# A change to a kernel

A Trainium2 kernel in raw Bass. Each change is traced through the code before it is run; then its result is given, and at the end why.

## The inputs

From the reference program:

~~~python
D_MODEL = 1024
BATCH = 1
SEQ = 1024
DEPTH = 1
DEC_BATCH = 8
DEC_SEQ = 4
PAST_LEN = 1024
PAGE_SIZE = 128
D_MIX = D_MODEL
MLA_HEADS = 8
QK_NOPE_DIM = 64
QK_ROPE_DIM = 32
QK_HEAD_DIM = QK_NOPE_DIM + QK_ROPE_DIM
V_HEAD_DIM = 64
Q_LORA_RANK = 256
KV_LORA_RANK = 128
MLA_WIDTH = MLA_HEADS * V_HEAD_DIM
RET_HEADS = 8
RET_DK = 64
RET_DV = 64
RET_WIDTH = RET_HEADS * RET_DV
RET_CHUNK = 128
ROPE_THETA = 10000.0
QUERY_BLOCK = 128
IN_SIZES = (Q_LORA_RANK, KV_LORA_RANK, QK_ROPE_DIM, RET_HEADS * RET_DK, RET_HEADS * RET_DK, RET_HEADS * RET_DV, RET_WIDTH)
D_IN = sum(IN_SIZES)
PEER_KEYS = 128
PEER_EXPERTS = PEER_KEYS * PEER_KEYS
PEER_HEADS = 8
PEER_QDIM = 256
PEER_TOPK = 16
PEER_BLOCK = 256
EPS = 1e-6
kernel_name = "hymba_mla_retnet_peer_step"
_drawn_inputs = setup_inputs
def setup_inputs(seed: int = 0) -> dict:
    key = jax.random.key(seed)
    ks = jax.random.split(key, 24)
    n_pages = PAST_LEN // PAGE_SIZE
    n_used = DEC_BATCH * n_pages
    n_pool = n_used + n_used // 4
    def nrm(k, shape, scale):
        return jax.random.normal(k, shape, jnp.float32) * scale
    def gain(k, shape):
        return 1.0 + 0.02 * jax.random.normal(k, shape, jnp.float32)
    page_table = jax.random.permutation(ks[0], n_pool)[:n_used].reshape(DEC_BATCH, n_pages).astype(jnp.int32)
    return {
        'x_prompt': nrm(ks[1], (BATCH, SEQ, D_MODEL), 1.0),
        'x_sample': nrm(ks[2], (DEC_BATCH, DEC_SEQ, D_MODEL), 1.0),
        'cache_kv_latent': nrm(ks[3], (DEPTH, n_pool, PAGE_SIZE, KV_LORA_RANK), 1.0),
        'cache_k_rope': nrm(ks[4], (DEPTH, n_pool, PAGE_SIZE, QK_ROPE_DIM), 1.0),
        'state_ret': nrm(ks[5], (DEPTH, DEC_BATCH, RET_HEADS, RET_DK, RET_DV), 0.5),
        'page_table': page_table,
        'attn_norm_w': gain(ks[6], (DEPTH, D_MODEL)),
        'w_in': nrm(ks[7], (DEPTH, D_MODEL, D_IN), D_MODEL ** -0.5),
        'q_a_norm_w': gain(ks[8], (DEPTH, Q_LORA_RANK)),
        'w_uq': nrm(ks[9], (DEPTH, Q_LORA_RANK, MLA_HEADS * QK_HEAD_DIM), Q_LORA_RANK ** -0.5),
        'q_norm_w': gain(ks[10], (DEPTH, QK_HEAD_DIM)),
        'kv_a_norm_w': gain(ks[11], (DEPTH, KV_LORA_RANK)),
        'w_ukv': nrm(ks[12], (DEPTH, KV_LORA_RANK, MLA_HEADS * (QK_NOPE_DIM + V_HEAD_DIM)), KV_LORA_RANK ** -0.5),
        'k_norm_w': gain(ks[13], (DEPTH, QK_HEAD_DIM)),
        'ret_norm_w': gain(ks[14], (DEPTH, RET_WIDTH)),
        'w_o': nrm(ks[15], (DEPTH, D_MIX, D_MODEL), D_MIX ** -0.5),
        'ffn_norm_w': gain(ks[16], (DEPTH, D_MODEL)),
        'w_peer_q': nrm(ks[17], (DEPTH, D_MODEL, PEER_HEADS * PEER_QDIM), D_MODEL ** -0.5),
        'peer_sub_keys1': nrm(ks[18], (DEPTH, PEER_KEYS, PEER_QDIM // 2), (PEER_QDIM // 2) ** -0.5),
        'peer_sub_keys2': nrm(ks[19], (DEPTH, PEER_KEYS, PEER_QDIM // 2), (PEER_QDIM // 2) ** -0.5),
        'peer_u': nrm(ks[20], (DEPTH, PEER_EXPERTS, D_MODEL), D_MODEL ** -0.5),
        'peer_v': nrm(ks[21], (DEPTH, PEER_EXPERTS, D_MODEL), 0.3),
    }
def setup_inputs(seed=0):
    import zlib
    import numpy as np
    out = dict(_drawn_inputs(seed))
    spreads = {}
    factors = {'q_a_norm_w': 8.0,
     'q_norm_w': 7.205,
     'k_norm_w': 8.0,
     'ret_norm_w': 3.692,
     'ffn_norm_w': 2.708}
    for name, (base, spread) in spreads.items():
        noise = np.random.default_rng([zlib.crc32(name.encode()), seed]).standard_normal(out[name].shape)
        drawn = base * np.exp(spread * noise) if base else spread * noise
        out[name] = __import__('jax').numpy.asarray(drawn.astype(out[name].dtype))
    for name, factor in factors.items():
        out[name] = (out[name] * factor).astype(out[name].dtype)
    return out
~~~

## The kernel

This version passes the check below. Parts that the changes do not touch are left out, as marked.

~~~python
from contextlib import ExitStack
import concourse.bass as bass
from concourse import mybir
ALU = mybir.AluOpType
ACT = mybir.ActivationFunctionType
F32 = mybir.dt.float32
I32 = mybir.dt.int32
U32 = mybir.dt.uint32
AX_X = mybir.AxisListType.X
P = 128
D = 1024
DC = D // P
TILES = 8
ST = 32
SEQS, STEPS = 8, 4
PAGES = 8
H = 8
NOPE, ROPE = 64, 32
QK = NOPE + ROPE
QR, KVR = 256, 128
LAT = QR + KVR + ROPE
K = 16
SLOTS = H * K
GROUPS, GS = 4, 32
# ... lines 25 to 30 left out
EPS = 1e-6
SCALE = QK ** -0.5
# ... lines 33 to 35 left out
        self.eng, self.sem, self.n, self.last = eng, sem, 0, None
    def done(self, instruction):
        instruction.then_inc(self.sem, 1)
        self.n += 1
        self.last = (self.sem, self.n)
    def raises(self, instruction, sem, value):
        instruction.then_inc(sem, 1)
        self.last = (sem, value)
    def wait(self, behind=0):
        if self.last is None:
            return
        sem, value = self.last
        if behind:
            assert sem is self.sem
            if value > behind:
                self.eng.wait_ge(sem, value - behind)
        else:
            self.eng.wait_ge(sem, value)
# ... lines 54 to 59 left out
def over(ap, axis, shape):
    return ap.unsqueeze(axis).to_broadcast(shape)
def hybrid_decoder_step(nc, x_prompt, x_sample, cache_latent, cache_rope, state, page_table,
# ... lines 63 to 69 left out
    with ExitStack() as ctx:
        def sb(name, shape, dt=F32):
            return ctx.enter_context(nc.sbuf_tensor(name, shape, dt))
        def sem(name):
            return ctx.enter_context(nc.semaphore(name))
        ps = ctx.enter_context(nc.psum_tensor("ps", [P, 8, 512], F32))
        acc = ps[:, 0:2, :]
        def bank(i, n=P, w=512):
            return ps[0:n, 2 + i, 0:w]
        ident = sb("ident", [P, P])
# ... lines 80 to 82 left out
        k_wb = sb("k_wb", [P, QK])
# ... lines 84 to 91 left out
        ptab = sb("ptab", [1, SEQS * PAGES], I32)
# ... lines 93 to 97 left out
        mix = sb("mix", [P, D])
        ss = sb("ss", [P, 4])
        lat = sb("lat", [P, LAT])
        latn = sb("latn", [P, QR + KVR])
        latT = sb("latT", [P, 3, P])
# ... lines 103 to 105 left out
        rq = sb("rq", [P, 512])
        rk = sb("rk", [P, 512])
        rv = sb("rv", [P, 512])
        rg = sb("rg", [P, 512])
        th = sb("th", [P, 512])
        R = sb("R", [P, 4, 64])
        root_x = sb("root_x", [P, 72])
        root_y = sb("root_y", [P, 72])
        root_t = sb("root_t", [P, 72])
# ... lines 115 to 117 left out
        sums = sb("sums", [P, H])
        xn = sb("xn", [P, 2, D])
# ... lines 120 to 129 left out
        arena = sb("arena", [P, 4352])
        junk = arena[:, 3072:4096]
        junk_lat = arena[:, 4096:4352]
        qbuf = arena[:, 0:768].rearrange("p (h d) -> p h d", h=H)
# ... lines 134 to 161 left out
        h_cur = sb("h_cur", [P, D])
# ... lines 163 to 166 left out
        coefs = sb("coefs", [P, SLOTS])
        dec_in = table[:, :].rearrange("p (h i) -> p h i", h=H)
        uq = wbuf[:, N_IN % 2].rearrange("p c n -> p (c n)")[:, 0:2 * 768].rearrange("p (c n) -> p c n", c=2)
# ... lines 170 to 184 stand in the diff
        QPT = vflat[:, 2304:2560].rearrange("p (b h s) -> p b h s", b=SEQS, h=H)
        OL = vflat[:, 2560:2816].rearrange("p (h b s) -> p h b s", h=H, b=SEQS)
# ... lines 187 to 200 stand in the diff
        same_s = table[:, 576:584]
# ... lines 202 to 207 stand in the diff
        w_in_buf = [sem("w_even_in"), sem("w_odd_in")]
# ... lines 209 to 252 left out
        gate_in = sem("gate_in")
# ... lines 254 to 258 left out
        dot_done = sem("dot_done")
# ... lines 260 to 262 left out
        acc_set = sem("acc_set")
# ... lines 264 to 268 left out
        y_stored = sem("y_stored")
# ... lines 270 to 273 left out
        s_cnew_in = sem("s_cnew_in")
# ... lines 275 to 278 left out
        s_ql_ready = sem("s_ql_ready")
        s_cross_ps = sem("s_cross_ps")
        s_cross_taken = sem("s_cross_taken")
        s_vexp = sem("s_vexp")
# ... lines 283 to 290 stand in the diff
        kn_ps = sem("kn_ps")
# ... lines 292 to 303 stand in the diff
        s_oT = sem("s_oT")
        N_CONST = 16
        PROJECT = [3, 3, 3, 3, 3, 5]
        QKV = [4, 4, 4, 3]
        ATTEND = [4] * H + [5, 5]
        OUT = [5, 5, 5, 3]
        PEER = [[2, 2], [2, 2], [2, 1], [2, 2], [2, 2], [1, 2], [2, 2], [1, 2], [2, 2]]
        TURN_OVER = 4
        def sites():
            bounds = []
            for t in range(TILES + 1):
                at = (t - 1) * SLOTS + sum(sum(two) for two in PEER[TURN_OVER:])
                if t < TILES:
# ... lines 317 to 323 stand in the diff
                    at += n
                    bounds.append(max(at, 0))
            assert at == SLOTS * TILES, at
# ... lines 327 to 342 left out
        def _(sp):
            for dst, src in ((ident, eye), (attn_wc, attn_w), (qa_wc, qa_w),
# ... lines 345 to 350 left out
                sp.dma_start(dst[:], src).then_inc(const_in, 16)
            def load_tile(t):
                if t:
                    sp.wait_ge(h_moved, t)
# ... lines 355 to 370 left out
            def load_mask(t):
                sp.wait_ge(inner_ready, t + 1)
                sp.dma_start(table[:, 0:(t + 1) * P], mask_rows[:, (TILES - 1 - t) * P:TILES * P]).then_inc(mask_in, 16)
            def front(t):
# ... lines 375 to 382 left out
                sp.wait_ge(scores_ready, H * (t + 1))
                sp.dma_start(table[:], ffn_w.partition_broadcast(P)).then_inc(ffn_in, 16)
# ... lines 385 to 389 left out
            def store_y(t):
                sp.wait_ge(y_ready, t + 1)
                if t < TILES:
                    y = y_prompt[t * P:(t + 1) * P, :].rearrange("(a q) d -> q a d", a=4)
                    sp.dma_start(y, ybuf[:]).then_inc(y_stored, 16)
                else:
                    y = y_sample.rearrange("(m c) d -> c m d", c=4)
                    for c in range(4):
                        sp.dma_start(y[c], ybuf[32 * c:32 * c + 8]).then_inc(y_stored, 16)
            load_tile(0)
            for t in range(TILES):
# ... lines 401 to 434 stand in the diff
            store_y(TILES - 1)
            store_y(TILES)
            sp.wait_ge(y_stored, 16 * (TILES + 4))
            sp.wait_ge(lat_stored, 32 * (TILES + 1))
            sp.wait_ge(s_R_stored, 16 * 32)
            sp.wait_ge(R_stored, 16)
        @block.gpsimd
        def _(pool):
            pool.iota(iota16[:], [[1, K]], channel_multiplier=0, allow_small_or_imprecise_dtypes=True).then_inc(const_set, 1)
            pool.memset(Z[:], 0.0).then_inc(const_set, 1)
            def u_rows(t, k):
# ... lines 446 to 448 left out
                if i >= U_RING:
                    pool.wait_ge(dot_done, i - U_RING + 1)
                of = 1 if t == TILES else t % 2
# ... lines 452 to 455 left out
            def v_rows(t, g, j):
# ... lines 457 to 459 left out
                at = g * GS + (j if t == TILES else (j % 4) * 8 + j // 4)
# ... lines 461 to 477 left out
        def _(pe):
# ... lines 479 to 668 left out
            def prompt_front(t, slots):
# ... lines 670 to 673 left out
                    slots()
# ... lines 675 to 730 stand in the diff
                queries(t, n)
                pe.wait_ge(rg_ready, t + 1)
                pe.wait_ge(s_q_ready, 1)
# ... lines 734 to 742 stand in the diff
                                   start=True, stop=True)
                mm.then_inc(s_ql_ps, 1)
                slots()
                pe.wait_ge(s_ql_ready, 1)
# ... lines 747 to 757 left out
                for h in range(H):
# ... lines 759 to 764 left out
                    pe.matmul(ps[a:a + 64, 7, :], kd[0:n, h * 64:(h + 1) * 64],
# ... lines 766 to 775 stand in the diff
                mm.then_inc(piece_done, 1)
# ... lines 777 to 801 left out
        def _(act):
            own = Steps(act, act_s)
            def gelu(t, g):
                act.wait_ge(dot_done, t * SLOTS + (g + 1) * GS)
                at = slice(g * GS, (g + 1) * GS)
# ... lines 807 to 964 left out
            def prompt_front(t, slots):
# ... lines 966 to 973 left out
                for s in range(H + 2):
# ... lines 975 to 997 stand in the diff
                own.raises(q_squares(t, n), squares, 4 * t + 3)
# ... lines 999 to 1007 stand in the diff
# ... lines 1008 to 1016 left out
            act.activation(xn[:, 1, 512:1024], bank(1), ACT.Copy).then_inc(xn_spread, 1)
# ... lines 1018 to 1023 left out
        def _(dve):
            own = Steps(dve, vec)
            def do(instruction_of, *args, behind=0, **kwargs):
                own.wait(behind)
                own.done(instruction_of(*args, **kwargs))
# ... lines 1029 to 1036 stand in the diff
                    do(dve.tensor_tensor, z, y, y, ALU.mult)
                    do(dve.scalar_tensor_tensor, out=z, in0=z, scalar=-0.5, in1=x, op0=ALU.mult, op1=ALU.mult)
                    do(dve.scalar_tensor_tensor, out=y, in0=z, scalar=1.5, in1=y, op0=ALU.add, op1=ALU.mult)
            def make_coefs(t, g):
                at = slice(g * GS, (g + 1) * GS)
# ... lines 1042 to 1046 left out
            def expert_slots(done, upto):
                for i in range(done, upto):
# ... lines 1049 to 1053 left out
                    dve.tensor_tensor_reduce(u, u, xn[:, 1 if t == TILES else t % 2], 1.0, 0.0, ALU.mult, ALU.add,
                                             dots[:, k:k + 1]).then_inc(dot_done, 1)
            def hand_numbers(t, g):
                if t >= 2 and g == 0:
                    dve.wait_ge(v_done, SLOTS * (t - 1))
                at = slice(g * GS, (g + 1) * GS)
                do_signal(handed, group_no(t, g) + 1, dve.transpose, codesT[:, t % 2, at], codes[:, t % 2, at])
            def hand_sample():
# ... lines 1062 to 1064 left out
                for j in range(4):
                    of = slice(32 * j, 32 * j + 32)
# ... lines 1067 to 1070 left out
            def turned_copy(t, j, n, scale):
                dve.wait_ge(turned, 3 * t + j + 1)
                src, dst = bank(0).rearrange("p (c q) -> p c q", c=4)[:, :, 0:n], xT[:, 0:4, 0:n]
# ... lines 1074 to 1082 left out
            def rotate(dst, src, cos, sin, tmp, shape, signal=None):
                half = shape[-1] // 2
                do(dve.tensor_tensor, tmp, src, cos, ALU.mult)
                do(dve.tensor_tensor, dst[:, :, 0:half], src[:, :, half:], sin[:, :, 0:half], ALU.mult, behind=1)
                do(dve.tensor_tensor, dst[:, :, half:], src[:, :, 0:half], sin[:, :, half:], ALU.mult, behind=2)
                if signal:
                    do_signal(*signal, dve.tensor_tensor, dst, dst, tmp, ALU.add)
                else:
                    do(dve.tensor_tensor, dst, dst, tmp, ALU.add)
            def heads(ap, d=64):
                return ap.rearrange("p (h d) -> p h d", d=d)
            def half(ap, a):
                return ap.rearrange("p (r a) d -> p a r d", a=2)[:, a]
# ... lines 1096 to 1310 left out
            def sample_queries():
# ... lines 1312 to 1314 left out
                do(dve.tensor_reduce, ms8[0:n, 0:8], heads(sqq[0:n], QK), AX_X, ALU.add)
                do(dve.tensor_scalar, root_x[0:n, 0:8], ms8[0:n, 0:8], 1.0 / QK, EPS, ALU.mult, ALU.add)
# ... lines 1317 to 1338 stand in the diff
                for g, b in ((0, 0), (1, 5)):
                    src = heads(bank(b, n), P)[:, :, 0:n]
                    dmat = half(dec_in_s[0:n].rearrange("p (h i) -> p h i", h=H), g)
                    own.wait()
# ... lines 1343 to 1365 left out
                do_signal(o_taken, t + 1, dve.tensor_tensor, oret[0:n], bank(1, n), crossv[0:n], ALU.add)
                group_mean(n)
# ... lines 1368 to 1415 stand in the diff
                sample_queries()
# ... lines 1417 to 1425 stand in the diff
# ... lines 1426 to 1441 left out
            dve.wait_ge(v_done, SLOTS * TILES - GS)
# ... lines 1443 to 1446 left out
def shape_constants():
    import numpy as np
    f = np.float32
    def rope(pos, width):
        half = width // 2
# ... lines 1452 to 1455 left out
    pos = np.concatenate([np.arange(TILES * P), TILES * P + np.tile(np.arange(STEPS), SEQS)])
    rope_rows = np.concatenate([rope(pos, ROPE), rope(pos, 64)], 1)
# ... lines 1458 to 1464 stand in the diff
        diff = i[None, :] - i[:, None]
        return np.where(diff[None] >= 0, np.exp(lg[:, None, None] * np.maximum(diff, 0)[None]), 0).astype(f)
# ... lines 1467 to 1471 left out
    same = (seq[:, None] == np.arange(SEQS)[None, :]).astype(f)
# ... lines 1473 to 1477 left out
    out = dict(
# ... lines 1479 to 1481 left out
        s_decay_in=s_in.reshape(ST, H * ST), s_decay_cross=np.exp(lg[None, :, None] * (s[:, None, None] + 1)) * same[:, None, :],
# ... lines 1483 to 1511 left out
        cache_latent=np.asarray(cache_kv_latent)[0], cache_rope=np.asarray(cache_k_rope)[0],
# ... lines 1513 to 1528 left out
        args.append(nc.dram_tensor(name, a.shape, mybir.dt.from_np(a.dtype), kind="ExternalInput").ap())
    for name, shape in outs.items():
        args.append(nc.dram_tensor(name, shape, F32, kind="ExternalOutput").ap())
# ... lines 1532 to 1537 left out
~~~

## The check

Each version is built for the chip and then run in the instruction-level simulator with its race detector on. The run must end, and the outputs must be finite and agree with the reference within bounds. A version can fail by a data race, a semaphore race, a deadlock, NaN or inf, wrong values, a read of memory that it has not written, or a refusal by the build. The simulator fills memory that was never written with NaN and refuses most reads of bytes that still belong to an earlier tile.

## Change 1, to the kernel above

~~~diff
--- before.py
+++ after.py
@@ -170,15 +170,21 @@
         ukv = wbuf[:, (N_IN + 1) % 2].rearrange("p c n -> p (c n)")
         uk, uv = ukv[:, 0:512], ukv[:, 512:1024]
         kflat = kT[:, :, :].rearrange("p h k -> p (h k)")
-        pg = kflat[:, 0:2560].rearrange("p (b j c) -> p b j c", b=2, j=PAGES)
-        cT = kflat[:, 2560:3584]
-        kpT = kflat[:, 3584:4608]
-        sqn = kflat[:, 4608:5632].rearrange("p (b c) -> p b c", b=2)
-        kp2 = kflat[:, 5632:6144].rearrange("p (j c) -> p j c", j=PAGES)
-        kpt = kflat[:, 6144:6400].rearrange("p (j c) -> p j c", j=PAGES)
-        sT = kflat[:, 6400:6688]
-        pT = kflat[:, 6688:6976]
-        prob = kflat[:, 6976:8004]
+        BATCH = 4
+        PG_RING = 6
+        pg = [kflat[:, KVR * PAGES * i:KVR * PAGES * (i + 1)] for i in range(PG_RING - 1)] + [xn[:, 0, :]]
+        cT = kflat[:, 5120:7168].rearrange("p (b c) -> p b c", b=2)
+        kpT = kflat[:, 7168:7680].rearrange("p (b c) -> p b c", b=2)
+        kp = kflat[:, 7680:7936]
+        kpt = kflat[:, 7936:8192]
+        qp4 = kflat[:, 5120:6144]
+        raw_rows = [arena[:, 1536:1792], arena[:, 1792:2048]] + [a[:, i * 256:(i + 1) * 256] for a in (rv, rg, th) for i in range(2)]
+        sqn = [rq, rk]
+        sT = arena[:, 0:1152].rearrange("p (j b c) -> p j b c", j=PAGES + 1, b=BATCH)
+        prob = arena[:, 1152:2180]
+        pT = arena[:, 2304:3456]
+        ss_k = arena[:, 3456:4032].rearrange("p (a b c) -> p a b c", a=2, b=BATCH)
+        root_s = (arena[:, 4032:4320], mix[:, 0:288], lat[:, 0:288])
         vflat = vN[:, :, :].rearrange("p t c -> p (t c)")
         Rs = vflat[:, 0:2048].rearrange("p (r b v) -> p r b v", r=4, b=SEQS)
         QT = vflat[:, 2048:2304].rearrange("p (b h s) -> p b h s", b=SEQS, h=H)
@@ -187,14 +193,15 @@
         qnT = vflat[:, 2816:2944].rearrange("p (r t) -> p r t", r=4)
         kp2n = vflat[:, 2944:3008]
         kpTn = vflat[:, 3008:3040]
-        ss_k = vflat[:, 3040:3112]
+        ss_new = vflat[:, 3040:3104]
         rpages = vflat[:, 3112:3624].rearrange("p (j c) -> p j c", j=PAGES)
         ol = vflat[:, 3624:3752]
-        qp = vflat[:, 3752:4008]
+        kpw8 = vflat[:, 3752:4008]
         s4 = vflat[:, 4008:4012]
         mask4 = vflat[:, 4012:4016]
         ones32 = vflat[:, 4016:4024]
         smx = vflat[:, 4024:4032]
+        ss_raw = vflat[:, 4032:4048].rearrange("p (b j) -> p b j", b=2)
         dec_in_s = table[:, 640:896]
         wkT = table[:, 0:512].rearrange("p (r l) -> p r l", r=4)
         cross_s = table[:, 512:576].rearrange("p (h b) -> p h b", h=H)
@@ -202,6 +209,8 @@
         dec_state_s = table[:, 584:588]
         dec_k_s = table[:, 588:596]
         cnew = xT[0:STEPS]
+        def page(b, j):
+            return pg[b % PG_RING][:, j * KVR:(j + 1) * KVR]
         const_in = sem("const_in")
         const_set = sem("const_set")
         tile_in = sem("tile_in")
@@ -283,8 +292,10 @@
         s_R_ps = sem("s_R_ps")
         s_R_ready = sem("s_R_ready")
         s_R_stored = sem("s_R_stored")
-        pages_in = [sem("pages_even_in"), sem("pages_odd_in")]
-        kp2_ready = sem("kp2_ready")
+        latents_in = [sem(f"latents_in_{i}") for i in range(PG_RING)]
+        raw_in = [sem(f"raw_in_{i}") for i in range(SEQS // 2)]
+        s_free = sem("s_free")
+        kp_ready = sem("kp_ready")
         pageT_ps = sem("pageT_ps")
         cT_ready = sem("cT_ready")
         kpT_ready = sem("kpT_ready")
@@ -292,12 +303,14 @@
         kn_sq = sem("kn_sq")
         kn_taken = sem("kn_taken")
         sT_ps = sem("sT_ps")
+        sT_copied = sem("sT_copied")
         sT_ready = sem("sT_ready")
         s_ps = sem("s_ps")
         s_max = sem("s_max")
         s_prob = sem("s_prob")
         s_pT_ps = sem("s_pT_ps")
-        s_pT = sem("s_pT")
+        s_pT_a = sem("s_pT_a")
+        s_pT_b = sem("s_pT_b")
         s_o_ps = sem("s_o_ps")
         s_o = sem("s_o")
         s_oT_ps = sem("s_oT_ps")
@@ -317,7 +330,7 @@
                     sizes = PROJECT + QKV + ATTEND + OUT
                     before, after = sum(PEER[:TURN_OVER], []), sum(PEER[TURN_OVER:], [])
                 else:
-                    sizes = PROJECT + [8, 8] + [7] * SEQS + OUT + [0] * len(sum(PEER, []))
+                    sizes = PROJECT + [8, 8] + [4] * SEQS + [4] * 6 + OUT + [0] * len(sum(PEER, []))
                     before, after = [SLOTS * TILES - at - sum(sizes)], []
                     assert before[0] >= 0
                 for n in sizes + before + after:
@@ -401,34 +414,44 @@
                 front(t)
             for dst, src in ((cross_s[0:ST], s_decay_cross), (same_s[0:ST], s_same),
                              (dec_state_s, s_decay_state), (dec_k_s[0:ST], s_decay_k),
-                             (dec_in_s[0:ST], s_decay_in), (rpages, rope_pages), (mask4[0:ST], mask_new)):
+                             (dec_in_s[0:ST], s_decay_in), (rpages, rope_pages), (mask4, mask_new)):
                 sp.dma_start(dst, src).then_inc(s_const_in, 16)
             for r in range(4):
                 for b in range(SEQS):
                     sp.dma_start(Rs[:, r, b, :], state[b, 2 * r:2 * r + 2].rearrange("h k v -> (h k) v")).then_inc(s_state_in, 16)
-            def load_pages(b):
-                if b >= 2:
-                    sp.wait_ge(s_o, b - 1)
+            def page_no(b, j):
+                return sp.value_load(ptab[0:1, b * PAGES + j:b * PAGES + j + 1], min_val=0, max_val=cache_latent.shape[0] - 1)
+            def load_latents(b):
                 for j in range(PAGES):
-                    page = sp.value_load(ptab[0:1, b * PAGES + j:b * PAGES + j + 1], min_val=0,
-                                         max_val=cache_latent.shape[0] - 1)
-                    sp.dma_start(pg[:, b % 2, j, 0:KVR], cache_latent[bass.ds(page, 1)].rearrange("o p c -> (o p) c")).then_inc(pages_in[b % 2], 16)
-                    sp.dma_start(pg[:, b % 2, j, KVR:], cache_rope[bass.ds(page, 1)].rearrange("o p c -> (o p) c")).then_inc(pages_in[b % 2], 16)
-            load_pages(0)
-            load_pages(1)
+                    sp.dma_start(page(b, j), cache_latent[bass.ds(page_no(b, j), 1)].rearrange("o p c -> (o p) c")).then_inc(latents_in[b % PG_RING], 16)
+            def load_raw(b):
+                for j in range(PAGES):
+                    sp.dma_start(raw_rows[b][:, j * ROPE:(j + 1) * ROPE],
+                                 cache_rope[bass.ds(page_no(b, j), 1)].rearrange("o p c -> (o p) c")).then_inc(raw_in[b // 2], 16)
+            for b in range(PG_RING - 1):
+                load_latents(b)
             for w in range(O_0):
                 load_piece(TILES, w)
             store_y(TILES - 2)
+            sp.wait_ge(gate_in, TILES)
+            for b in range(2):
+                load_raw(b)
+            sp.wait_ge(dot_done, SLOTS * (TILES - 1))
+            load_latents(PG_RING - 1)
             store_latents(TILES, lat_sample, pe_sample, ST)
             for b in range(SEQS):
                 sp.dma_start(cnew[:, b, :], latn[b * STEPS:(b + 1) * STEPS, QR:QR + KVR]).then_inc(s_cnew_in, 16)
+            sp.wait_ge(s_free, 1)
             for b in range(2, SEQS):
-                load_pages(b)
+                load_raw(b)
             sp.wait_ge(s_R_ready, 4)
             for b in range(SEQS):
                 for r in range(4):
                     sp.dma_start(R_sample[b, 2 * r:2 * r + 2].rearrange("h k v -> (h k) v"), Rs[:, r, b, :]).then_inc(s_R_stored, 16)
             sp.dma_start(R_prompt.rearrange("(r h) k v -> (h k) r v", h=2), R[:]).then_inc(R_stored, 16)
+            sp.wait_ge(s_o, 1)
+            for b in range(PG_RING, SEQS):
+                load_latents(b)
             sp.dma_start(table[:], ffn_w.partition_broadcast(P)).then_inc(ffn_in, 16)
             for w in range(O_0, PIECES):
                 load_piece(TILES, w)
@@ -675,56 +698,78 @@
                 out(t, P, slots)
                 for s in range(H + 1):
                     peer(t, s, P, slots)
-            def sample_sequence(b):
-                pe.wait_ge(pages_in[b % 2], 16 * 2 * PAGES * (b // 2 + 1))
-                pe.wait_ge(kp2_ready, b + 1)
+            def pages_turn(b):
+                pe.wait_ge(latents_in[b % PG_RING], 16 * PAGES * (b // PG_RING + 1))
+                pe.wait_ge(kp_ready, b + 1)
                 if b:
-                    pe.wait_ge(s_oT, b)
+                    pe.wait_ge(cT_ready, b)
+                    pe.wait_ge(kpT_ready, b)
                 for j in range(PAGES):
-                    pe.transpose(ps[:, 2 + j // 4, (j % 4) * P:(j % 4 + 1) * P], pg[:, b % 2, j, 0:KVR], ident[:])
-                for j in range(PAGES):
-                    mm = pe.transpose(ps[0:64, 4 + j // 4, (j % 4) * P:(j % 4 + 1) * P], kp2[:, j, :], ident[:])
+                    pe.transpose(ps[:, 2 + j // 4, (j % 4) * P:(j % 4 + 1) * P], page(b, j), ident[:])
+                for q in range(2):
+                    mm = pe.transpose(ps[:, 4, q * P:(q + 1) * P], kp[:, q * P:(q + 1) * P], ident[:])
                 mm.then_inc(pageT_ps, 1)
+            def key_norms(b):
                 pe.wait_ge(cT_ready, b + 1)
-                pe.wait_ge(kpT_ready, b + 1)
                 for j in range(PAGES + 1):
                     m = (PAGES + 1) * b + j
                     if m >= 2:
                         pe.wait_ge(kn_sq, m - 1)
-                    lhs = cT[:, j * P:(j + 1) * P] if j < PAGES else latT[:, 2, b * STEPS:(b + 1) * STEPS]
+                    lhs = cT[:, b % 2, j * P:(j + 1) * P] if j < PAGES else latT[:, 2, b * STEPS:(b + 1) * STEPS]
                     n = P if j < PAGES else STEPS
                     pe.matmul(ps[0:n, 6 + m % 2, :], lhs, uk, start=True, stop=True).then_inc(kn_ps, 1)
+            def page_scores(b):
+                pe.wait_ge(kpT_ready, b + 1)
+                if b:
+                    pe.wait_ge(sT_copied, b)
+                q = QT[:, b].rearrange("p h s -> p (h s)")
                 for j in range(PAGES + 1):
                     n = P if j < PAGES else STEPS
-                    c = cT[:, j * P:(j + 1) * P] if j < PAGES else latT[:, 2, b * STEPS:(b + 1) * STEPS]
-                    k = kpT[:, j * P:(j + 1) * P] if j < PAGES else kpTn[:, b * STEPS:(b + 1) * STEPS]
-                    q = QT[:, b].rearrange("p h s -> p (h s)")
-                    qr = QPT[:, b].rearrange("p h s -> p (h s)")
-                    pe.matmul(ps[0:n, 2, j * 32:(j + 1) * 32], c, q, start=True, stop=False)
-                    pe.matmul(ps[0:n, 2, j * 32:(j + 1) * 32], k[0:32], qr[0:32], start=False, stop=True)
+                    a = 32 * (j % 4)
+                    c = cT[:, b % 2, j * P:(j + 1) * P] if j < PAGES else latT[:, 2, b * STEPS:(b + 1) * STEPS]
+                    k = kpT[a:a + 32, b % 2, (j // 4) * P:(j // 4 + 1) * P] if j < PAGES else kpTn[0:32, b * STEPS:(b + 1) * STEPS]
+                    pe.matmul(ps[0:n, 5, j * 32:(j + 1) * 32], c, q, start=True, stop=False)
+                    mm = pe.matmul(ps[0:n, 5, j * 32:(j + 1) * 32], k, QPT[a:a + 32, b].rearrange("p h s -> p (h s)"), start=False, stop=True)
+                mm.then_inc(sT_ps, 1)
+            def batch_softmax(i, slots):
+                pe.wait_ge(sT_ready, i + 1)
+                pe.wait_ge(kn_sq, (PAGES + 1) * (5 if i == 0 else SEQS))
+                for j in range(PAGES):
+                    pe.transpose(ps[:, 6 + j // 4, (j % 4) * P:(j % 4 + 1) * P], sT[:, j].rearrange("p b c -> p (b c)"), ident[:])
+                pe.transpose(ps[:, 5, 304:304 + STEPS], sT[0:STEPS, PAGES].rearrange("p b c -> p (b c)"),
+                             ident[0:STEPS, 0:STEPS]).then_inc(s_ps, 1)
+                slots()
+                pe.wait_ge(s_prob, i + 1)
+                for j in range(PAGES):
+                    pe.transpose(ps[:, 6 + j // 4, (j % 4) * P:(j % 4 + 1) * P], prob[:, j * P:(j + 1) * P], ident[:])
+                pe.transpose(ps[0:STEPS, 5, 0:P], prob[:, 1024:1028], ident[:]).then_inc(s_pT_ps, 1)
+                slots()
+                pe.wait_ge(s_pT_a, i + 1)
+                pe.wait_ge(s_pT_b, i + 1)
+                if i == 0:
+                    pe.wait_ge(s_cnew_in, 16 * SEQS)
                 for j in range(PAGES + 1):
                     n = P if j < PAGES else STEPS
-                    k = kpT[:, j * P:(j + 1) * P] if j < PAGES else kpTn[:, b * STEPS:(b + 1) * STEPS]
-                    mm = pe.matmul(ps[0:n, 3, j * 8:(j + 1) * 8], k[32:64], ones32[32:64], start=True, stop=True)
-                mm.then_inc(sT_ps, 1)
-                pe.wait_ge(sT_ready, b + 1)
-                for j in range(PAGES):
-                    pe.transpose(ps[0:32, 4 + j // 4, (j % 4) * P:(j % 4 + 1) * P], sT[:, j * 32:(j + 1) * 32], ident[:])
-                pe.wait_ge(kn_sq, (PAGES + 1) * (b + 1))
-                pe.transpose(ps[0:32, 6, 0:STEPS], sT[0:STEPS, 256:288], ident[0:STEPS, 0:STEPS]).then_inc(s_ps, 1)
-                pe.wait_ge(s_prob, b + 1)
-                for j in range(PAGES):
-                    pe.transpose(ps[:, 2, j * 32:(j + 1) * 32], prob[0:32, j * P:(j + 1) * P], ident[0:32, 0:32])
-                pe.transpose(ps[0:STEPS, 2, 256:288], prob[0:32, 1024:1028], ident[0:32, 0:32]).then_inc(s_pT_ps, 1)
-                pe.wait_ge(s_pT, b + 1)
-                if b == 0:
-                    pe.wait_ge(s_cnew_in, 16 * SEQS)
-                for j in range(PAGES):
-                    pe.matmul(ps[0:32, 3, 0:KVR], pT[:, j * 32:(j + 1) * 32], pg[:, b % 2, j, 0:KVR],
-                              start=(j == 0), stop=False)
-                pe.matmul(ps[0:32, 3, 0:KVR], pT[0:STEPS, 256:288], cnew[:, b, :], start=False, stop=True).then_inc(s_o_ps, 1)
-                pe.wait_ge(s_o, b + 1)
-                pe.transpose(ps[:, 4, 0:32], ol[0:32, :], ident[0:32, 0:32]).then_inc(s_oT_ps, 1)
+                    for c in range(BATCH):
+                        b = BATCH * i + c
+                        mm = pe.matmul(ps[32 * c:32 * c + 32, 5, P:2 * P], pT[0:n, j * P + 32 * c:j * P + 32 * c + 32],
+                                       page(b, j) if j < PAGES else cnew[:, b, :], start=(j == 0), stop=(j == PAGES))
+                mm.then_inc(s_o_ps, 1)
+                slots()
+                pe.wait_ge(s_o, i + 1)
+                pe.transpose(ps[:, 5, 2 * P:3 * P], ol[:, :], ident[:]).then_inc(s_oT_ps, 1)
+            def sample_sequences(slots):
+                pages_turn(0)
+                for b in range(SEQS):
+                    if b + 1 < SEQS:
+                        pages_turn(b + 1)
+                    key_norms(b)
+                    slots()
+                    if b == BATCH:
+                        batch_softmax(0, slots)
+                        pe.wait_ge(s_oT, 1)
+                    page_scores(b)
+                batch_softmax(1, slots)
             def sample_front(slots):
                 t, n = TILES, ST
                 project_all(t, n, slots)
@@ -734,9 +779,11 @@
                 for r in range(4):
                     pe.transpose(ps[:, 2, r * 32:(r + 1) * 32], mix[0:n, r * P:(r + 1) * P], ident[0:n, 0:n])
                 for h in range(H):
-                    pe.transpose(ps[0:32, 3, h * 32:(h + 1) * 32], qp[0:n, h * 32:(h + 1) * 32], ident[0:n, 0:n])
+                    pe.transpose(ps[:, 3, h * 32:(h + 1) * 32], qp4[0:n, h * P:(h + 1) * P], ident[0:n, 0:n])
                 pe.transpose(ps[0:64, 4, 0:32], kp2n[0:n, :], ident[0:n, 0:n]).then_inc(s_q_ps, 1)
                 pe.wait_ge(s_q_copied, 1)
+                for b in range(SEQS):
+                    pe.matmul(ps[0:STEPS, 4, 256 + b * H:256 + (b + 1) * H], kpTn[32:64, b * STEPS:(b + 1) * STEPS], ones32[32:64], start=True, stop=True)
                 for h in range(H):
                     a = 64 * (h % 2)
                     mm = pe.matmul(ps[:, 4 + h % 2, (h // 2) * 32:(h // 2 + 1) * 32], wkT[a:a + 64, h // 2, :], qnT[a:a + 64, h // 2, :],
@@ -766,10 +813,8 @@
                               mix[0:n, (h % 2) * 512:(h % 2 + 1) * 512], start=True, stop=True).then_inc(s_R_ps, 1)
                 pe.wait_ge(o_taken, t + 1)
                 slots()
-                for b in range(SEQS):
-                    sample_sequence(b)
-                    slots()
-                pe.wait_ge(s_oT, SEQS)
+                sample_sequences(slots)
+                pe.wait_ge(s_oT, 2)
                 for h in range(H):
                     mm = pe.matmul(ps[0:n, 2, h * 64:(h + 1) * 64], OL[:, h].rearrange("p b s -> p (b s)"),
                                    uv[:, h * 64:(h + 1) * 64], start=True, stop=True)
@@ -975,23 +1020,53 @@
                     attention(t, s)
                     slots()
                 out_and_peer(t, P, slots, P if t + 1 < TILES else ST)
-            def sample_sequence(b):
+            def pages_turned(b):
                 act.wait_ge(pageT_ps, b + 1)
+                if b >= 2:
+                    act.wait_ge(sT_ps, b - 1)
                 own.wait()
-                own.done(act.activation(cT[:, 0:512], bank(0), ACT.Copy))
-                own.raises(act.activation(cT[:, 512:1024], bank(1), ACT.Copy), cT_ready, b + 1)
+                own.done(act.activation(cT[:, b % 2, 0:512], bank(0), ACT.Copy))
+                own.raises(act.activation(cT[:, b % 2, 512:1024], bank(1), ACT.Copy), cT_ready, b + 1)
+                own.raises(act.activation(kpT[:, b % 2, :], bank(2, P, 256), ACT.Copy), kpT_ready, b + 1)
+            def key_squares(b):
                 for j in range(PAGES + 1):
                     m = (PAGES + 1) * b + j
                     n = P if j < PAGES else STEPS
                     act.wait_ge(kn_ps, m + 1)
                     if m >= 2:
                         act.wait_ge(kn_taken, m - 1)
-                    own.raises(act.activation(sqn[0:n, m % 2, :], ps[0:n, 6 + m % 2, :], ACT.Square), kn_sq, m + 1)
-                act.wait_ge(s_max, b + 1)
-                own.done(act.activation(prob[0:32, 0:1024], ps[0:32, 4:6, :].rearrange("p a b -> p (a b)"), ACT.Exp,
-                                        bias=smx[0:32, 3:4], scale=SCALE, accum_out=smx[0:32, 4:5]))
-                own.raises(act.activation(prob[0:32, 1024:1028], s4[0:32], ACT.Exp, bias=smx[0:32, 3:4], scale=SCALE,
-                                          accum_out=smx[0:32, 5:6]), s_prob, b + 1)
+                    own.raises(act.activation(sqn[m % 2][0:n, :], ps[0:n, 6 + m % 2, :], ACT.Square), kn_sq, m + 1)
+            def scores_copied(b):
+                act.wait_ge(sT_ps, b + 1)
+                c = b % BATCH
+                own.wait()
+                own.done(act.activation(sT[:, 0:PAGES, c, :], ps[:, 5, 0:256].rearrange("p (j c) -> p j c", j=PAGES), ACT.Copy))
+                own.raises(act.activation(sT[0:STEPS, PAGES, c, :], ps[0:STEPS, 5, 256:288], ACT.Copy), sT_copied, b + 1)
+            def batch_softmax(i, slots):
+                slots()
+                act.wait_ge(s_max, i + 1)
+                own.wait()
+                own.done(act.activation(prob[:, 0:1024], ps[:, 6:8, :].rearrange("p a b -> p (a b)"), ACT.Exp,
+                                        bias=smx[:, 3:4], scale=SCALE, accum_out=smx[:, 4:5]))
+                own.raises(act.activation(prob[:, 1024:1028], s4, ACT.Exp, bias=smx[:, 3:4], scale=SCALE,
+                                          accum_out=smx[:, 5:6]), s_prob, i + 1)
+                slots()
+                act.wait_ge(s_pT_ps, i + 1)
+                if i == 0:
+                    act.wait_ge(y_stored, 16 * (TILES - 1))
+                own.raises(act.activation(pT[:, 0:512], ps[:, 6, :], ACT.Copy), s_pT_a, i + 1)
+                slots()
+            def sample_sequences(slots):
+                pages_turned(0)
+                for b in range(SEQS):
+                    if b + 1 < SEQS:
+                        pages_turned(b + 1)
+                    key_squares(b)
+                    if b == BATCH:
+                        batch_softmax(0, slots)
+                    slots()
+                    scores_copied(b)
+                batch_softmax(1, slots)
             def sample_front(slots):
                 t, n = TILES, ST
                 project(t, n, slots)
@@ -999,9 +1074,7 @@
                 slots()
                 retention(t, n, (3, 4))
                 slots()
-                for b in range(SEQS):
-                    sample_sequence(b)
-                    slots()
+                sample_sequences(slots)
                 out_and_peer(t, n, slots, 0)
                 gate_exps(t, n)
                 slots()
@@ -1029,8 +1102,8 @@
             def do_signal(sem_, value, instruction_of, *args, behind=0, **kwargs):
                 own.wait(behind)
                 own.raises(instruction_of(*args, **kwargs), sem_, value)
-            def root(n, w):
-                x, y, z = (a[0:n, 0:w] for a in (root_x, root_y, root_t))
+            def root(n, w, at=(root_x, root_y, root_t)):
+                x, y, z = (a[0:n, 0:w] for a in at)
                 do(dve.tensor_scalar, y.bitcast(I32), x.bitcast(I32), 1, None, ALU.logical_shift_right)
                 do(dve.tensor_scalar, y.bitcast(I32), y.bitcast(I32), -1.0, float(0x5f3759df), ALU.mult, ALU.add)
                 for _ in range(3):
@@ -1317,22 +1390,22 @@
                 root(n, 8)
                 norm_queries(n, True)
                 do(dve.tensor_tensor, heads(mix[0:n, 0:512]), qbuf[0:n, :, 0:NOPE], over(k_wb[0:n, 0:NOPE], 1, [n, H, NOPE]), ALU.mult)
-                do(dve.tensor_copy, heads(qp[0:n], ROPE), qbuf[0:n, :, NOPE:])
+                do(dve.tensor_copy, qp4[0:n].rearrange("p (h q c) -> p h q c", h=H, q=4), over(qbuf[0:n, :, NOPE:], 2, [n, H, 4, ROPE]))
                 rotated_key(kp2n[0:n, 0:32], n)
                 do_signal(s_q_ready, 1, dve.tensor_tensor, kp2n[0:n, 32:64], lat[0:n, QR + KVR:], lat[0:n, QR + KVR:], ALU.mult)
                 dve.wait_ge(s_q_ps, 1)
                 do(dve.tensor_copy, qnT[:].rearrange("p r t -> p (r t)"), bank(0, P, 128))
-                for b in range(SEQS):
-                    do(dve.tensor_copy, QPT[0:32, b], bank(1, 32, 256).rearrange("p (h b s) -> p h b s", h=H, b=SEQS)[:, :, b, :])
+                do(dve.tensor_copy, QPT, bank(1, P, 256).rearrange("p (h b s) -> p b h s", h=H, b=SEQS))
                 do_signal(s_q_copied, 1, dve.tensor_copy, kpTn[0:64], bank(2, 64, 32))
                 dve.wait_ge(s_ql_ps, 1)
-                for b in range(SEQS):
-                    for a in range(2):
-                        src = bank(2 + a, P, 128).rearrange("p (h b s) -> p h b s", h=4, b=SEQS)[:, :, b, :]
-                        if (b, a) != (SEQS - 1, 1):
-                            do(dve.tensor_copy, half(QT[:, b], a), src)
-                        else:
-                            do_signal(s_ql_ready, 1, dve.tensor_copy, half(QT[:, b], a), src)
+                do(dve.tensor_copy, ss_new[0:STEPS], ps[0:STEPS, 4, 256:320])
+                for a in range(2):
+                    src = bank(2 + a, P, 128).rearrange("p (r b s) -> p b r s", r=4, b=SEQS)
+                    dst = QT.rearrange("p b (r a) s -> p a b r s", a=2)[:, a]
+                    if a == 0:
+                        do(dve.tensor_copy, dst, src)
+                    else:
+                        do_signal(s_ql_ready, 1, dve.tensor_copy, dst, src)
             def sample_retention():
                 t, n = TILES, ST
                 dve.wait_ge(inner_ps, t + 1)
@@ -1368,48 +1441,76 @@
                 group_spread(n)
                 group_root(n)
                 group_gate(n)
-            def sample_sequence(b):
-                dve.wait_ge(pages_in[b % 2], 16 * 2 * PAGES * (b // 2 + 1))
-                raw = pg[:, b % 2, :, KVR:]
-                do(dve.tensor_tensor, kp2[:, :, 32:64], raw, over(k_wb[:, NOPE:], 1, [P, PAGES, ROPE]), ALU.mult)
-                rotate(kp2[:, :, 0:32], kp2[:, :, 32:64], rpages[:, :, 0:32], rpages[:, :, 32:64], kpt, [P, PAGES, ROPE])
-                do_signal(kp2_ready, b + 1, dve.tensor_tensor, kp2[:, :, 32:64], raw, raw, ALU.mult)
-                dve.wait_ge(pageT_ps, b + 1)
-                do(dve.tensor_copy, kpT[0:64, 0:512], bank(2, 64))
-                do_signal(kpT_ready, b + 1, dve.tensor_copy, kpT[0:64, 512:1024], bank(3, 64))
+                do_signal(s_free, 1, dve.memset, ss_k[:], 1.0)
+            def pages_keys(b):
+                if b % 2 == 0:
+                    dve.wait_ge(raw_in[b // 2], 16 * 2 * PAGES)
+                if b:
+                    dve.wait_ge(pageT_ps, b)
+                raw, k3, tmp = (heads(a, ROPE) for a in (raw_rows[b], kp, kpt))
+                do(dve.tensor_tensor, heads(kpw8, ROPE), raw, over(k_wb[:, NOPE:], 1, [P, PAGES, ROPE]), ALU.mult)
+                rotate(k3, heads(kpw8, ROPE), rpages[:, :, 0:32], rpages[:, :, 32:64], tmp, [P, PAGES, ROPE], (kp_ready, b + 1))
+                do(dve.tensor_tensor, tmp, raw, raw, ALU.mult)
+                do(dve.tensor_reduce, ss_raw[:, b % 2], tmp, AX_X, ALU.add)
+            def key_sums(b):
+                i, c = divmod(b, BATCH)
                 for j in range(PAGES + 1):
                     m = (PAGES + 1) * b + j
                     n = P if j < PAGES else STEPS
                     dve.wait_ge(kn_sq, m + 1)
-                    do_signal(kn_taken, m + 1, dve.tensor_reduce, ss_k[0:n, j * 8:(j + 1) * 8], heads(sqn[0:n, m % 2, :]), AX_X, ALU.add)
-                dve.wait_ge(sT_ps, b + 1)
-                do(dve.tensor_tensor, ss_k[:, 0:64], ss_k[:, 0:64], bank(1, P, 64), ALU.add)
-                do(dve.tensor_tensor, ss_k[0:STEPS, 64:72], ss_k[0:STEPS, 64:72], ps[0:STEPS, 3, 64:72], ALU.add)
-                do(dve.tensor_scalar, root_x[:, 0:72], ss_k, 1.0 / QK, EPS, ALU.mult, ALU.add)
-                root(P, 72)
-                do(dve.tensor_tensor, heads(sT[:, 0:256], STEPS), heads(bank(0, P, 256), STEPS),
-                   over(root_y[:, 0:64], 2, [P, 64, STEPS]), ALU.mult)
-                do_signal(sT_ready, b + 1, dve.tensor_tensor, heads(sT[0:STEPS, 256:288], STEPS), heads(ps[0:STEPS, 2, 256:288], STEPS),
-                          over(root_y[0:STEPS, 64:72], 2, [STEPS, H, STEPS]), ALU.mult)
-                dve.wait_ge(s_ps, b + 1)
-                do(dve.tensor_reduce, smx[0:32, 0:1], ps[0:32, 4:6, :].rearrange("p a b -> p (a b)"), AX_X, ALU.max)
-                do(dve.tensor_tensor, s4[0:32], bank(4, 32, STEPS), mask4[0:32], ALU.add)
-                do(dve.tensor_reduce, smx[0:32, 1:2], s4[0:32], AX_X, ALU.max)
-                do(dve.tensor_tensor, smx[0:32, 2:3], smx[0:32, 0:1], smx[0:32, 1:2], ALU.max)
-                do_signal(s_max, b + 1, dve.tensor_scalar, smx[0:32, 3:4], smx[0:32, 2:3], -SCALE, None, ALU.mult)
-                dve.wait_ge(s_pT_ps, b + 1)
-                do(dve.tensor_copy, pT[:, 0:256], bank(0, P, 256))
-                do_signal(s_pT, b + 1, dve.tensor_copy, pT[0:STEPS, 256:288], ps[0:STEPS, 2, 256:288])
-                dve.wait_ge(s_prob, b + 1)
-                do(dve.tensor_tensor, smx[0:32, 6:7], smx[0:32, 4:5], smx[0:32, 5:6], ALU.add)
-                do(dve.reciprocal, smx[0:32, 6:7], smx[0:32, 6:7])
-                dve.wait_ge(s_o_ps, b + 1)
-                do_signal(s_o, b + 1, dve.tensor_scalar, ol[0:32], bank(1, 32, KVR), smx[0:32, 6:7], None, ALU.mult)
-                dve.wait_ge(s_oT_ps, b + 1)
-                do_signal(s_oT, b + 1, dve.tensor_copy, OL[:, :, b, :], heads(bank(2, P, 32), STEPS))
+                    do_signal(kn_taken, m + 1, dve.tensor_reduce, ss_k[0:n, i, c, j * 8:(j + 1) * 8], heads(sqn[m % 2][0:n, :]), AX_X, ALU.add)
+                pages = ss_k[:, i, c, 0:64].rearrange("p (j h) -> p j h", j=PAGES)
+                do(dve.tensor_tensor, pages, pages, over(ss_raw[:, b % 2], 2, [P, PAGES, H]), ALU.add)
+            def scores_scaled(i):
+                new = ss_k[0:STEPS, i, :, 64:72]
+                do(dve.tensor_tensor, new, new, ss_new[0:STEPS, 32 * i:32 * i + 32].rearrange("p (b h) -> p b h", b=BATCH), ALU.add)
+                do(dve.tensor_scalar, root_s[0][:], ss_k[:, i].rearrange("p b c -> p (b c)"), 1.0 / QK, EPS, ALU.mult, ALU.add)
+                root(P, 288, root_s)
+                ry = root_s[1].rearrange("p (b c) -> p b c", b=BATCH)
+                dve.wait_ge(sT_copied, BATCH * (i + 1))
+                for c in range(BATCH):
+                    of = sT[:, 0:PAGES, c, :].rearrange("p j (h s) -> p j h s", h=H)
+                    do(dve.tensor_tensor, of, of, over(ry[:, c, 0:64].rearrange("p (j h) -> p j h", j=PAGES), 3, [P, PAGES, H, STEPS]), ALU.mult, behind=min(c, 1))
+                of = sT[0:STEPS, PAGES].rearrange("p b (h s) -> p b h s", h=H)
+                do_signal(sT_ready, i + 1, dve.tensor_tensor, of, of, over(ry[0:STEPS, :, 64:72], 3, [STEPS, BATCH, H, STEPS]), ALU.mult)
+            def batch_softmax(i, slots):
+                slots()
+                dve.wait_ge(s_ps, i + 1)
+                do(dve.tensor_reduce, smx[:, 0:1], ps[:, 6:8, :].rearrange("p a b -> p (a b)"), AX_X, ALU.max)
+                do(dve.tensor_tensor, s4, ps[:, 5, 304:304 + STEPS], mask4, ALU.add)
+                do(dve.tensor_reduce, smx[:, 1:2], s4, AX_X, ALU.max)
+                do(dve.tensor_tensor, smx[:, 2:3], smx[:, 0:1], smx[:, 1:2], ALU.max)
+                do_signal(s_max, i + 1, dve.tensor_scalar, smx[:, 3:4], smx[:, 2:3], -SCALE, None, ALU.mult)
+                slots()
+                dve.wait_ge(s_pT_ps, i + 1)
+                if i == 0:
+                    dve.wait_ge(y_stored, 16 * (TILES - 1))
+                do(dve.tensor_copy, pT[:, 512:1024], ps[:, 7, :])
+                do_signal(s_pT_b, i + 1, dve.tensor_copy, pT[0:STEPS, 1024:1152], ps[0:STEPS, 5, 0:P])
+                dve.wait_ge(s_prob, i + 1)
+                do(dve.tensor_tensor, smx[:, 6:7], smx[:, 4:5], smx[:, 5:6], ALU.add)
+                do(dve.reciprocal, smx[:, 6:7], smx[:, 6:7])
+                slots()
+                dve.wait_ge(s_o_ps, i + 1)
+                do_signal(s_o, i + 1, dve.tensor_scalar, ol, ps[:, 5, P:2 * P], smx[:, 6:7], None, ALU.mult)
+                dve.wait_ge(s_oT_ps, i + 1)
+                do_signal(s_oT, i + 1, dve.tensor_copy, OL[:, :, BATCH * i:BATCH * (i + 1), :],
+                          ps[:, 5, 2 * P:3 * P].rearrange("p (b h s) -> p h b s", b=BATCH, h=H))
+            def sample_sequences(slots):
+                pages_keys(0)
+                for b in range(SEQS):
+                    if b + 1 < SEQS:
+                        pages_keys(b + 1)
+                    if b == BATCH:
+                        scores_scaled(0)
+                    key_sums(b)
+                    if b == BATCH:
+                        batch_softmax(0, slots)
+                    slots()
+                scores_scaled(1)
+                batch_softmax(1, slots)
             def sample_front(slots):
                 t, n = TILES, ST
-                do(dve.memset, ss_k[:], 1.0)
                 do_signal(s_set, 1, dve.memset, ones32[:], 1.0)
                 project(t, n, slots)
                 dve.wait_ge(s_const_in, 16 * 7)
@@ -1417,9 +1518,7 @@
                 slots()
                 sample_retention()
                 slots()
-                for b in range(SEQS):
-                    sample_sequence(b)
-                    slots()
+                sample_sequences(slots)
                 dve.wait_ge(piece_done, PIECES * t + O_0)
                 do_signal(wide_ready, 3 * t + 2, dve.tensor_copy, mix[0:n, 0:512], bank(0, n))
                 out_and_peer(t, n, slots, 0)
@@ -1458,7 +1557,7 @@
     rope_pages = rope(np.arange(PAGES * P), ROPE).reshape(PAGES, P, 64).transpose(1, 0, 2)
     q, c = np.arange(P)[:, None], np.arange((2 * TILES - 1) * P)[None, :]
     mask_rows = np.where(c - (TILES - 1) * P <= q, 0.0, -1e30).astype(f)
-    mask_new = np.where(np.arange(STEPS)[None, :] <= (np.arange(ST) % STEPS)[:, None], 0.0, -1e30).astype(f)
+    mask_new = np.where(np.arange(STEPS)[None, :] <= (np.arange(P) % STEPS)[:, None], 0.0, -1e30).astype(f)
     lg = np.log1p(-np.power(f(2.0), f(-5.0) - np.arange(H, dtype=f))).astype(f)
     def inner(c):
         i = np.arange(c, dtype=f)
~~~

### Trace

1. Hunks in order.
 - Aliases: `pg` becomes six rings, five in `kflat[0:5120]` and one in `xn[:,0,:]`. `cT` and `kpT` are doubled. `qp4` lies over `cT`. `raw_rows` go in `arena`, `rv`, `rg`, `th`, and `sqn` in `rq`/`rk`. `sT`, `prob`, `pT`, `ss_k` and `root_s[0]` are in `arena`, with root scratch in `mix` and `lat`. `vflat` gains `ss_new`, `kpw8`, `ss_raw`.
 - Semaphores: `latents_in[6]`, `raw_in[4]`, `s_free`, `kp_ready`, `sT_copied`, `s_pT_a/b`.
 - Slot sizes: 14 calls of 4 replace 8 of 7.
 - SP: latents and rope rows load separately, the latents of sequences 6 and 7 after `s_o`.
 - PE, ACT, DVE: per-sequence softmax becomes two batches of four on 128 partitions. Scores use ps 5, key norms ps 6/7, page transposes ps 2, 3, 4.
 - `mask_new` gets 128 rows.

2. Do the aliases fit? In `kflat`, latents end at 5120, `cT` at 7168, `kpT` at 7680, `kp` at 7936, `kpt` at 8192, which is 8 by 1024. In `arena`, `sT` ends at 1152, `prob` at 2180, `pT` at 3456, `ss_k` at 4032 (2·4·72=576), the root input at 4320, below 4352. In `vflat`, `ss_raw` ends at 4048 and `smx` at 4032. Nothing in simultaneous use overlaps. `raw_rows[0:2]` at 1536:2048 lie under `prob`, but they are read by `pages_keys(0)` and `(1)`, well before the DVE raises `s_max` 1.

3. Slot totals: tile 8 starts at 7·128+18=914. Then 20+16+32+24+18=110 reaches 1024, so `before` is 0 and the assertion holds. Call counts: PE 8+3+3, ACT 8+3+3, DVE 8+3+3, all 14.

4. Could differing slot positions deadlock? Slots 0..13 end at 954, 958, ..., 1006. The group boundary 960 is inside slot 2 and 992 inside slot 10. PE slot 10 follows `key_norms(7)`. DVE slot 10 follows `key_sums(7)`, which needs only key squares, so neither waits on the other's later work. At batch 0, PE has slot 7 before the `s_oT_ps` transpose while DVE takes slot 7 after `s_oT`. PE slot 7 would need dots of its own range only across a group boundary, and 978..982 has none. The ring depths are left out, so a very short ring cannot be excluded. No printed line gives a cycle.

5. SP order: latents 0..4 enter `kT` after `front(7)`, where `scores_ready` reached 64, so `kT` has been read. `xn[:,0]` serves tile 6; `wait_ge(dot_done, 896)` covers its dots, and that count is met before the sample front starts at 914. Rope rows 2..7 wait `s_free`, raised after `group_gate`. Latents 6 and 7 wait `s_o` 1; PE needs them in `pages_turn(6)` at b=5, after batch 0. Their waits are for 16·8·2=256, on `latents_in[0]` and `latents_in[1]`, matching. `raw_in[k]` receives 16 DMAs in all and is awaited at 256, the full count, as the Trainium skill's DMA page requires.

6. Loop b=0: PE turns 0 after `kp_ready` 1, then turns 1 after `cT_ready` 1 and `kpT_ready` 1. DVE overwrites `kp` for 1 after `pageT_ps` 1. ACT fills `cT[:,1]`. Key norms m=0..8 alternate ps 6/7 behind `kn_sq`, with `sqn` behind `kn_taken`. `page_scores(0)` writes ps 5, then ACT copies. b=1 waits `sT_copied` 1. ACT's third fill of `cT` waits `sT_ps` 1, closing the reuse.

7. b=4: PE turns 5 and does `key_norms(4)`. DVE first needs `sT_copied` 4, given by ACT at b=3, then raises `sT_ready` 1 and does `key_sums(4)`. ACT's squares need `kn_taken`, which arrives. PE waits `kn_sq` 45 before transposing into 6/7. After `s_prob`, transposes reuse 6/7. ACT reads bank 6 as DVE reads bank 7, so there is no shared bank. The output matmuls wait both `s_pT`. `page_scores(4)` waits `s_oT` 1. At b=7 the same chain holds, then batch 1 waits `kn_sq` 72.

8. Does interleaving four accumulation groups in ps 5, 128:256, lose sums? Each group writes `ps[32*c:32*c+32]`, a distinct quadrant. The PSUM page says a first matmul clears the bank only over the quadrants it writes. The four groups are independent.

9. Layout: `kp` transposed puts page j at partitions 32(j%4), column block j//4, as `page_scores` reads. `qp4` holds four copies, so `QPT[a:a+32]` matches. `kpTn[0:32]` pairs with a=0 at j=8. The batch partition is 32c+4h+s, so mask row % 4 is s, and `mask4` is now full. `OL` unpacks `(b h s)` correctly.

10. Norm sums: `ss_new` at ps 4, 256:320 is indexed b·8+h, and batch i takes 32i:32i+32. Those matmuls wait `s_q_copied`, after ps 4 was copied and after `ones32` was set on the DVE. Rows 4.. of `ss_k` new-token columns are 1.0 from the memset, so the root over 288 columns is finite. The skipped-wait assertion `sem is self.sem`: `behind=min(c, 1)` is 0 at c=0, and later ones follow `own.done`. In `rotate` the first product uses `done` too. The writes allowed to overlap are disjoint.

11. Operand rules: new DVE patterns have at most three free dims. PSUM writes come from PE only. Each DVE op has at most one PSUM tensor input. Matmul row starts are 0, 32, 64, 96, all allowed.

12. Does `prob` race with the store of y? Both `pT` writers wait `y_stored` 112, so `ybuf` seems to meet 2304:3328, yet the `prob` write to 1152:2180 comes before that wait. If `ybuf` started at 2048, columns 2048:2180 would be written ahead of that wait. The definition of `ybuf` and earlier waits on `y_stored` are left out, so this stays open. The same goes for `gate_in` guarding 1536:2048.

13. Late writes: `table` reloads after `s_R_ready` 4 and `s_o` 1, past every reader of the decays. Output pieces over `uk`/`uv` depend on unseen waits in `load_piece`. The old order also issued them with sequences 6 and 7 unfinished, so those waits must hold them back by themselves.

14. Weighing: no printed line shows a fault. The riskiest access is the `prob`/`pT` region of `arena` against the y store, closed for `pT` by `wait_ge(y_stored, 16 * (TILES - 1))` and only unproven for `prob`. The riskiest ring reuse, latents 6 and 7, is closed by `sp.wait_ge(s_o, 1)`. The forecast is a pass, with a data race as the main alternative.

Verdict before the run: it passes the check (chance of passing: 66 in 100).

### Result

The version failed with a data race.

~~~text
PsumBankConflict: PSUM bank conflict (core 0): PE WRITE(ps) and the earlier PE WRITE(ps) both use PSUM bank 5, partitions 0-31, and nothing orders them: the earlier instruction is PE instruction #5483 and engine PE is only synchronized with PE instructions through #5471. PSUM collision: two Tensor Engine matmuls from different row tiles (stationary operands at SBUF partitions 0 and 32, tiling mode 32x128) write the same PSUM bank quadrant (partitions 0-127 and 0-127) without ordering. The PE array runs different row tiles of one tiling mode concurrently; on trn2 this is NRT error 1004 (PSUM_COLLISION) at 4 or more fp32 columns per matmul and silently wrong sums at 1-2 columns.
Prior Instruction I-18294 :  PE Matmult out=[dt.float32@ps_set+2560:[[4096, 128], [1, 32]]] in=[dt.float32@vN_set+2304:[[4096, 32], [1, 32]], dt.float32@kT_set+7168:[[8192, 32], [1, 128]]] start_tensor_calc=False stop_tensor_calc=True tile_size=(32, 128) tile_position=(0, 0) 
Current Instruction I-18296 :  PE Matmult out=[dt.float32@ps_set+2592:[[4096, 128], [1, 32]]] in=[dt.float32@vN_set+133376:[[4096, 32], [1, 32]], dt.float32@kT_set+269312:[[8192, 32], [1, 128]]] start_tensor_calc=False stop_tensor_calc=True tile_size=(32, 128) tile_position=(32, 0) 
~~~

## Trying a fix

The message names two PE writes to bank 5. The prior one starts at ps column 2560, the current one at 2592: pages 0 and 1 in `page_scores(0)`. Offsets 133376 = 32·4096 + 2304 and 269312 = 32·8192 + 7168 put the current operands at partition 32; the prior ones start at 0. The new `a = 32 * (j % 4)` makes these 32-row rope products use four row tiles, each writing all 128 output partitions. No wait separates them; queue order does not suffice. Every page change has this fault, including page 7's row 96 to the new token's row 0. A repair must await each rope product before the next. Its own semaphore does this while keeping packed `kpT`, bank 5 and each start/accumulate pair. Other printed row-tile changes in a bank are separated by handshakes or differ in tile size.

~~~diff
--- before.py
+++ after.py
@@ -305,4 +305,5 @@
         sT_ps = sem("sT_ps")
         sT_copied = sem("sT_copied")
+        row_done = sem("row_done")
         sT_ready = sem("sT_ready")
         s_ps = sem("s_ps")
@@ -727,8 +728,12 @@
                     n = P if j < PAGES else STEPS
                     a = 32 * (j % 4)
+                    if j:
+                        pe.wait_ge(row_done, PAGES * b + j)
                     c = cT[:, b % 2, j * P:(j + 1) * P] if j < PAGES else latT[:, 2, b * STEPS:(b + 1) * STEPS]
                     k = kpT[a:a + 32, b % 2, (j // 4) * P:(j // 4 + 1) * P] if j < PAGES else kpTn[0:32, b * STEPS:(b + 1) * STEPS]
                     pe.matmul(ps[0:n, 5, j * 32:(j + 1) * 32], c, q, start=True, stop=False)
                     mm = pe.matmul(ps[0:n, 5, j * 32:(j + 1) * 32], k, QPT[a:a + 32, b].rearrange("p h s -> p (h s)"), start=False, stop=True)
+                    if j < PAGES:
+                        mm.then_inc(row_done, 1)
                 mm.then_inc(sT_ps, 1)
             def batch_softmax(i, slots):
~~~

Each sequence raises `row_done` eight times. Before page j the PE awaits `8*b + j`, exactly the increments issued so far, so no cycle or early pass arises. The new-token product alone raises `sT_ps`, and `sT_copied` separates sequences. One semaphore is added. The main risk is a second fault in the batch softmax, above all `prob` against the unseen `ybuf`, or in a wait hidden in `load_piece` for the sample's output pieces over `uk`/`uv`; the run stopped before the batch softmax or those pieces were reached. Chance of passing: 77 in 100.

The patched version passed the check.

The pass confirms that ordering the rope products answers the message; the patched version was not run on a chip. The patch cures the fault and keeps packed `kpT`. Each wait also holds back the next `c, q` product, which the message does not name. "Every page change has this fault, including page 7's" goes too far: the new-token product has `STEPS` = 4 output partitions, not 128, and no run tested that pair. "A repair must await each rope product" is false: 128-row products with zeroed query rows need no wait.

## Why change 1 failed

The PSUM page of the Trainium skill and the message give the rule: row tiles of one mode may not write one bank quadrant at once, and disjoint columns do not help. The old kernel kept row tile 0 (`k[0:32]`) in bank 2 and row tile 32 (`k[32:64]`) in bank 3.

On a chip the page gives error 1004 for such overlap; whether the `c, q` matmul between prevents it is not settled.

The trace in hindsight. Step 11 stopped short: "Matmul row starts are 0, 32, 64, 96, all allowed." The sentence is true, but it checked the legality of each start and not what four starts mean when they share a bank. Step 9 had the very fact, page j at partitions 32(j%4), and used it only for layout. Step 8 asked about bank 5 but only about `first_mm` clearing, for the output matmuls. Its answer holds for those matmuls, but it did not look at the row tiles of the score matmuls in the same bank. Step 14 was then false in saying that no printed line shows a fault, and it placed the main risk in the `prob`/`pT` region instead of bank 5.

The printed lines sufficed: `a = 32 * (j % 4)` beside `ps[0:n, 5, j * 32:(j + 1) * 32]`, with no wait in the loop. The kept matmul `ps[:, 4 + h % 2, ...]` with `wkT[a:a + 64, ...]`, `a = 64 * (h % 2)`, shows one bank per row tile.

The slot and alias numbers of steps 2 to 4 recount correctly. Step 12 named no certain fault; the patched version leaves the `prob`, `pT` and `y_stored` lines as they are, and it passed.

To carry over. When a change packs small-K matmul operands at different start partitions, list for each matmul its row tile and its output bank and quadrant, and look for two row tiles of one mode meeting in one bank quadrant without a wait.
